# A change to a kernel

A Trainium2 kernel in Tile for eight cores. Each change is traced through the code before it is run; then its result is given, and at the end why.

## The inputs

From the reference program:

~~~python
D_MODEL = 2048
BATCH = 1
SEQ = 512
DEPTH = 2
N_MIXERS = 2
N_SSD_LAYERS = (DEPTH + 1) // 2
N_SB_LAYERS = DEPTH // 2
PLE_DIM = 256
SSD_EXPAND = 2
SSD_D_INNER = SSD_EXPAND * D_MODEL
SSD_HEAD_DIM = 64
SSD_N_HEADS = SSD_D_INNER // SSD_HEAD_DIM
SSD_N_GROUPS = 8
SSD_HEADS_PER_GROUP = SSD_N_HEADS // SSD_N_GROUPS
SSD_D_STATE = 128
SSD_D_CONV = 4
SSD_CHUNK = 128
SSD_CONV_DIM = SSD_D_INNER + 2 * SSD_N_GROUPS * SSD_D_STATE
SSD_IN_DIM = SSD_D_INNER + SSD_CONV_DIM + SSD_N_HEADS
SB_HEAD_DIM = 128
SB_N_HEADS = D_MODEL // SB_HEAD_DIM
SB_WIDTH = SB_N_HEADS * SB_HEAD_DIM
SB_QBLOCK = 128
NORM_EPS = 1e-6
GATED_NORM_EPS = 1e-5
kernel_name = "ssd_stickbreaking_interleaved_ple"
_drawn_inputs = setup_float32
def setup_float32(seed: int = 0) -> dict:
    key = jax.random.key(0)
    ks = jax.random.split(key, 24)
    f32 = jnp.float32
    nrm = lambda k, shape, sc: jax.random.normal(k, shape, f32) * sc
    dt0 = jnp.exp(jax.random.uniform(ks[7], (N_SSD_LAYERS, SSD_N_HEADS), f32)
                  * (math.log(0.1) - math.log(0.001)) + math.log(0.001))
    return {
        "x": nrm(ks[0], (BATCH, SEQ, D_MODEL), 1.0),
        "p": nrm(ks[1], (DEPTH, BATCH, SEQ, PLE_DIM), 1.0),
        "norm_w": 1.0 + nrm(ks[2], (DEPTH, D_MODEL), 0.02),
        "ssd_in_w": nrm(ks[3], (N_SSD_LAYERS, D_MODEL, SSD_IN_DIM), D_MODEL ** -0.5),
        "ssd_conv_w": nrm(ks[4], (N_SSD_LAYERS, SSD_D_CONV, SSD_CONV_DIM), SSD_D_CONV ** -0.5),
        "ssd_conv_b": nrm(ks[5], (N_SSD_LAYERS, SSD_CONV_DIM), 0.02),
        "ssd_dt_bias": dt0 + jnp.log(-jnp.expm1(-dt0)),
        "ssd_a_log": jnp.log(jax.random.uniform(ks[8], (N_SSD_LAYERS, SSD_N_HEADS), f32, 1.0, 16.0)),
        "ssd_d": 1.0 + nrm(ks[9], (N_SSD_LAYERS, SSD_N_HEADS), 0.02),
        "ssd_gnorm_w": 1.0 + nrm(ks[10], (N_SSD_LAYERS, SSD_D_INNER), 0.02),
        "ssd_out_w": nrm(ks[11], (N_SSD_LAYERS, SSD_D_INNER, D_MODEL), SSD_D_INNER ** -0.5),
        "sb_in_w": nrm(ks[12], (N_SB_LAYERS, D_MODEL, 4 * SB_WIDTH), D_MODEL ** -0.5),
        "sb_qn_w": 1.0 + nrm(ks[13], (N_SB_LAYERS, SB_HEAD_DIM), 0.02),
        "sb_kn_w": 1.0 + nrm(ks[14], (N_SB_LAYERS, SB_HEAD_DIM), 0.02),
        "sb_out_w": nrm(ks[15], (N_SB_LAYERS, SB_WIDTH, D_MODEL), SB_WIDTH ** -0.5),
        "ple_norm_w": 1.0 + nrm(ks[16], (DEPTH, D_MODEL), 0.02),
        "ple_gate_w": nrm(ks[17], (DEPTH, D_MODEL, D_MODEL), D_MODEL ** -0.5),
        "ple_proj_w": nrm(ks[18], (DEPTH, PLE_DIM, D_MODEL), 0.5 * PLE_DIM ** -0.5),
    }
def setup_float32(seed=0):
    import zlib
    import numpy as np
    out = dict(_drawn_inputs(seed))
    spreads = {}
    factors = {'ssd_conv_b': 2.789,
     'ssd_d': 5.352,
     'ssd_gnorm_w': 4.082,
     'sb_qn_w': 8.0,
     'sb_kn_w': 8.0,
     'ple_norm_w': 8.0}
    for name, (base, spread) in spreads.items():
        noise = np.random.default_rng([zlib.crc32(name.encode()), seed]).standard_normal(out[name].shape)
        drawn = base * np.exp(spread * noise) if base else spread * noise
        out[name] = __import__('jax').numpy.asarray(drawn.astype(out[name].dtype))
    for name, factor in factors.items():
        out[name] = (out[name] * factor).astype(out[name].dtype)
    return out
def setup_inputs():
    return {k: jnp.asarray(v).astype(jnp.bfloat16) for k, v in setup_float32(0).items()}
~~~

## The kernel

This version passes the check below. Lines that stand in the diff are not repeated here, as marked.

~~~python
from concourse import bass, mybir
from concourse.masks import make_identity
BF = mybir.dt.bfloat16
F32 = mybir.dt.float32
ACT = mybir.ActivationFunctionType
ALU = mybir.AluOpType
GROUPS = [list(range(8))]
NCH = 4
L = 128
D = 2048
KT = 16
EPS = 1e-6
GEPS = 1e-5
def input_shard_spec():
    ax = ("core_a", "core_b", "hbm")
    return {
        "x": (None, None, ax),
        "norm_w": (None, ax),
        "ssd_dt_bias": (None, ax),
        "ssd_a_log": (None, ax),
        "ssd_d": (None, ax),
        "ssd_gnorm_w": (None, ax),
        "ssd_out_w": (None, None, ax),
        "sb_out_w": (None, None, ax),
        "ple_norm_w": (None, ax),
        "ple_gate_w": (None, None, ax),
        "ple_proj_w": (None, None, ax),
    }
def bc_in(ap, n):
    p, m = ap.shape
    return ap.unsqueeze(2).to_broadcast([p, m, n])
def bc_mid(ap, n):
    p, m = ap.shape
    return ap.unsqueeze(1).to_broadcast([p, n, m])
def kernel(tc, ins, outs):
    nc = tc.nc
    ins = {k: v[tuple(slice(None) for _ in v.shape)] for k, v in ins.items()}
    V, S, P, T, SP = nc.vector, nc.scalar, nc.gpsimd, nc.tensor, nc.sync
    pid_sp = nc.sync.partition_id()
    pid_ac = nc.scalar.partition_id()
    x = ins["x"][0]
    in_w = ins["ssd_in_w"][0]
    sb_w = ins["sb_in_w"][0]
    out = outs[0][0]
    P0_cm = tc.tile_pool(name="keep", bufs=1)
    P0 = P0_cm.__enter__()
    work_cm = tc.tile_pool(name="work", bufs=2)
    work = work_cm.__enter__()
    ps_mm_cm = tc.tile_pool(name="psmm", bufs=4, space=bass.MemoryType.PSUM)
    ps_mm = ps_mm_cm.__enter__()
    ps_tp_cm = tc.tile_pool(name="pstp", bufs=2, space=bass.MemoryType.PSUM)
    ps_tp = ps_tp_cm.__enter__()
    ps_sm_cm = tc.tile_pool(name="pssm", bufs=2, space=bass.MemoryType.PSUM)
    ps_sm = ps_sm_cm.__enter__()
    def mm(shape):
        return ps_mm.tile(shape, F32, name="mm", tag="mm")
    def tpp(shape):
# ... lines 58 to 77 stand in the diff
    SL_bf = P0.tile([128, 128], BF, name="SL_bf")
    mats = P0.tile([128, 3, 128], F32, name="mats")
    nhalf = P0.tile([128, 8], F32, name="nhalf")
# ... lines 81 to 146 stand in the diff
    V.memset(mats[:], 1.0)
    V.memset(one_bf[:], 1.0)
    P.affine_select(out=mats[:, 0, :], in_=mats[:, 0, :], pattern=[[1, 128]], compare_op=ALU.is_ge, fill=0.0, base=0, channel_multiplier=-1)
    P.affine_select(out=mats[:, 1, :], in_=mats[:, 1, :], pattern=[[-1, 128]], compare_op=ALU.is_gt, fill=0.0, base=0, channel_multiplier=1)
    tps = tpp([128, 4])
    T.transpose(tps[:], nstage[:], ident[0:4, 0:4])
    V.tensor_copy(cols[:, 0:4], tps[:])
    def tapcol(t, j):
        i = CW + (4 * t + j if j < 4 else 16 + 4 * (j - 4) + t)
# ... lines 156 to 162 stand in the diff
    sems = iter(cc.sems)
    def bcast(dst, src, pat):
        sem = next(sems)
        inc = cc.remote_dma_broadcast_einops(dst, src, remote_sem=sem, repeat=pat)
        cc.wait_inc(sem, inc, acquire=[dst])
    def rstd_of(dst, src, n, scale, eps):
# ... lines 169 to 183 stand in the diff
        r = work.tile([128, 1], F32, name=nm, tag=nm, bufs=4)
        rstd_of(r[:], ssum[:], 1, scale, eps)
        return r
# ... lines 187 to 194 stand in the diff
    tps = tpp([128, 40])
    T.transpose(tps[:], stage[:], ident[0:40, 0:40])
    V.tensor_copy(cols[:, 4:44], tps[:])
    V.tensor_scalar(qk_w[:], cols[:, QN:QN + 1], cols[:, QN + 1:QN + 2], 128.0 ** -0.5, op0=ALU.mult, op1=ALU.mult)
# ... lines 199 to 225 stand in the diff
            V.scalar_tensor_tensor(dv[:, 0, c * 8:(c + 1) * 8], dtp[:, c, :], rx[c][:], rows24[:, 0:8], op0=ALU.mult, op1=ALU.add)
# ... lines 227 to 501 stand in the diff
~~~

## The check

Each version is built for the chip and then run in the instruction-level simulator with its race detector on. The run must end, and the outputs must be finite and agree with the reference within bounds. A version can fail by a data race, a semaphore race, a deadlock, NaN or inf, wrong values, a read of memory that it has not written, or a refusal by the build. The simulator fills memory that was never written with NaN and refuses most reads of bytes that still belong to an earlier tile. Tile gives a tile its slot at its first write; tiles of one tag take their slots in the order in which the code first writes them, while other ready work may be reordered; a deadlock over slots is found when the kernel is built.

## Change 1, to the kernel above

~~~diff
--- before.py
+++ after.py
@@ -58,20 +58,37 @@
         return ps_tp.tile(shape, BF, name="tp", tag="tp")
     def smp(shape):
         return ps_sm.tile(shape, F32, name="sm", tag="sm")
+    def f520(nm):
+        return work.tile([128, 520], F32, name=nm, tag="f520", bufs=5)
+    def b512(nm):
+        return work.tile([128, 512], BF, name=nm, tag="b512", bufs=8)
+    def f256(nm):
+        return work.tile([128, 256], F32, name=nm, tag="f256", bufs=4)
+    def b256(nm):
+        return work.tile([128, 256], BF, name=nm, tag="b256", bufs=5)
+    def heads(ap):
+        return ap.rearrange("p (h d) -> p h d", h=8)
     ygat = [P0.tile([128, 8, 4, L], BF, name=f"ygat{c}") for c in range(NCH)]
     agp = [P0.tile([128, 2, 8, 129], F32, name=f"agp{i}") for i in range(2)]
     agat = [agp[c // 2][:, c % 2] for c in range(NCH)]
-    bgat = [P0.tile([128, 8, 129], F32, name=f"bgat{c}") for c in range(NCH)]
+    bgat = [P0.tile([128, 8, 129], F32, name=f"bgat{c}")[:] for c in range(NCH)]
     ogat = [ygat[c][:, :, 0:2, :] for c in range(NCH)]
     W_out = P0.tile([128, 32, 256], BF, name="W_out")
     W_pr = P0.tile([128, 4, 256], BF, name="W_pr")
+    W_g0 = P0.tile([128, KT, 256], BF, name="W_g0")
+    W_x = P0.tile([128, KT, 512], BF, name="W_x")
+    W_bc = P0.tile([128, 2, KT, 128], BF, name="W_bc")
+    W_z = P0.tile([128, KT, 512], BF, name="W_z")
+    W_dt = P0.tile([128, KT, 8], BF, name="W_dt")
+    W_vg = W_x
+    W_qk = [P0.tile([128, 8, 512], BF, name="W_qk0")[:], W_bc[:].rearrange("p a k c -> p (a k c)").rearrange("p (k c) -> p k c", c=512)]
+    wz = W_z[:].rearrange("p k c -> p (k c)").rearrange("p (a k c) -> p a k c", a=2, c=256)
+    W_so, W_g1 = wz[:, 0], wz[:, 1]
     h = P0.tile([128, NCH, 256], F32, name="h")
+    p_sb = h[:].bitcast(BF).rearrange("p c (l f) -> p (c l) f", l=2)
     xs = P0.tile([128, NCH, 256], BF, name="xs")
     pph = P0.tile([128, 2 * NCH, 256], BF, name="pph")
-    W_g0 = P0.tile([128, KT, 256], BF, name="W_g0")
-    W_qk = [P0.tile([128, 8, 512], BF, name="W_qk0")]
     ident = P0.tile([128, 128], BF, name="ident")
-    identf = P0.tile([128, 128], F32, name="identf")
     one_bf = P0.tile([1, 128], BF, name="one_bf")
     qk_w = P0.tile([128, 1], F32, name="qk_w")
     U_bf = P0.tile([128, 128], BF, name="U_bf")
@@ -81,66 +98,83 @@
     halfc = P0.tile([128, 1], F32, name="halfc")
     cols = P0.tile([128, 64], F32, name="cols")
     rows24 = P0.tile([128, 24], F32, name="rows24")
-    A_cm = tc.tile_pool(name="ssd", bufs=1)
-    A = A_cm.__enter__()
-    W_x = A.tile([128, KT, 512], BF, name="W_x")
-    W_z = A.tile([128, KT, 512], BF, name="W_z")
-    W_b = A.tile([128, KT, 128], BF, name="W_b")
-    W_c = A.tile([128, KT, 128], BF, name="W_c")
-    W_dt = A.tile([128, KT, 8], BF, name="W_dt")
-    rb = A.tile([128, 512], F32, name="rb")
-    xpre = A.tile([128, 6, 515], BF, name="xpre")
-    dec = [A.tile([128, 8, 128], BF, name=f"dec{c}") for c in range(NCH)]
-    stf = A.tile([128, 512], F32, name="stf")
-    stage = A.tile([40, 128], BF, name="stage")
-    nstage = A.tile([4, 128], BF, name="nstage")
-    p_sb = h[:].bitcast(BF).rearrange("p c (l f) -> p (c l) f", l=2)
-    srow = A.tile([1, 24], BF, name="srow")
+    diagD = P0.tile([128, 4, 128], BF, name="diagD")
+    rb = P0.tile([128, 512], F32, name="rb")
+    xpre = P0.tile([128, 6, 259], BF, name="xpre")
+    dec = [P0.tile([128, 8, 128], BF, name=f"dec{c}") for c in range(NCH)]
+    stf = P0.tile([128, 512], F32, name="stf")
+    stage = P0.tile([40, 128], BF, name="stage")
+    nstage = P0.tile([4, 128], BF, name="nstage")
+    srow = P0.tile([1, 24], BF, name="srow")
+    dt = P0.tile([128, NCH * 8], F32, name="dt")
+    adt = P0.tile([128, NCH * 8], F32, name="adt")
+    ex = P0.tile([128, 3, NCH * 8], F32, name="ex")
+    dv = P0.tile([128, 4, NCH * 8], F32, name="dv")
+    ea = P0.tile([128, 8], F32, name="ea")
+    kT = P0.tile([128, 2, 512], BF, name="kT")
+    vv = P0.tile([128, NCH, 256], BF, name="vv")
+    order_cm = tc.manual_schedule(engines={mybir.EngineType.PE, mybir.EngineType.SP})
+    order_cm.__enter__()
     sbv = sb_w.rearrange("(k p) (j c) -> p k j c", p=128, j=4)
     cw, cb = ins["ssd_conv_w"][0], ins["ssd_conv_b"]
     NW0, NW1, PN, GN, CW, CB, QN = 0, 2, 4, 8, 12, 36, 42
     def row(c0, n):
         return stage[c0 - 4:c0 - 4 + n, :]
+    def load_x(q):
+        return SP.dma_start(
+            out=W_x[:, :, q * 256:(q + 1) * 256],
+            in_=in_w[:, bass.ds(pid_sp * 512 + 4096 + q * 256, 256)].rearrange("(k p) c -> p k c", p=128),
+        )
     SP.dma_start(out=xs[:], in_=x.rearrange("(c p) f -> p c f", p=128))
     S.dma_start(out=nstage[:], in_=ins["norm_w"].rearrange("l (k p) -> (l k) p", p=128))
     P.dma_start(out=srow[:, 0:8], in_=ins["ssd_dt_bias"])
     P.dma_start(out=srow[:, 8:16], in_=ins["ssd_a_log"])
     P.dma_start(out=srow[:, 16:24], in_=ins["ssd_d"])
-    SP.dma_start(out=W_b[:], in_=in_w[:, bass.ds(pid_sp * 128 + 8192, 128)].rearrange("(k p) c -> p k c", p=128))
+    SP.dma_start(out=row(PN, 4), in_=ins["ple_norm_w"].rearrange("l (k p) -> (l k) p", p=128))
+    SP.dma_start(out=row(GN, 4), in_=ins["ssd_gnorm_w"][0].rearrange("(k p) -> k p", p=128))
     for t in range(4):
         S.dma_start(out=row(CW + 4 * t, 4), in_=cw[t, bass.ds(pid_ac * 512, 512)].rearrange("(k p) -> k p", p=128))
     S.dma_start(out=row(CW + 16, 4), in_=cw[:, bass.ds(pid_ac * 128 + 4096, 128)])
     S.dma_start(out=row(CW + 20, 4), in_=cw[:, bass.ds(pid_ac * 128 + 5120, 128)])
-    SP.dma_start(out=W_c[:], in_=in_w[:, bass.ds(pid_sp * 128 + 9216, 128)].rearrange("(k p) c -> p k c", p=128))
-    S.dma_start(out=row(CB, 4), in_=cb[0, bass.ds(pid_ac * 512, 512)].rearrange("(k p) -> k p", p=128))
-    S.dma_start(out=row(CB + 4, 1), in_=cb[:, bass.ds(pid_ac * 128 + 4096, 128)])
-    S.dma_start(out=row(CB + 5, 1), in_=cb[:, bass.ds(pid_ac * 128 + 5120, 128)])
-    P.dma_start(out=row(PN, 4), in_=ins["ple_norm_w"].rearrange("l (k p) -> (l k) p", p=128))
-    P.dma_start(out=row(GN, 4), in_=ins["ssd_gnorm_w"][0].rearrange("(k p) -> k p", p=128))
-    P.dma_start(out=row(QN, 1), in_=ins["sb_qn_w"])
-    P.dma_start(out=row(QN + 1, 1), in_=ins["sb_kn_w"])
-    SP.dma_start(out=W_dt[:], in_=in_w[:, bass.ds(pid_sp * 8 + 10240, 8)].rearrange("(k p) c -> p k c", p=128))
-    for q in range(2):
-        SP.dma_start(
-            out=W_x[:, :, q * 256:(q + 1) * 256],
-            in_=in_w[:, bass.ds(pid_sp * 512 + 4096 + q * 256, 256)].rearrange("(k p) c -> p k c", p=128),
-        )
-    for q in range(2):
-        SP.dma_start(
-            out=W_z[:, q * 8:(q + 1) * 8, :],
-            in_=in_w[q * 1024:(q + 1) * 1024, bass.ds(pid_sp * 512, 512)].rearrange("(k p) c -> p k c", p=128),
-        )
-    for q in range(4):
-        SP.dma_start(
-            out=W_out[:, q * 8:(q + 1) * 8, :],
-            in_=ins["ssd_out_w"][0, q * 1024:(q + 1) * 1024, :].rearrange("(k p) c -> p k c", p=128),
-        )
-    SP.dma_start(out=W_pr[:], in_=ins["ple_proj_w"].rearrange("l (k p) c -> p (l k) c", p=128))
-    SP.dma_start(out=p_sb, in_=ins["p"].rearrange("l b (c q) f -> q (l b c) f", q=128))
-    for q in range(2):
-        SP.dma_start(out=W_g0[:, q * 8:(q + 1) * 8, :], in_=ins["ple_gate_w"][0, q * 1024:(q + 1) * 1024, :].rearrange("(k p) c -> p k c", p=128))
-    for j in range(2):
-        SP.dma_start(out=W_qk[0][:, :, j * 256:(j + 1) * 256], in_=sbv[:, 0:8, j, bass.ds(pid_sp * 256, 256)])
+    SP.dma_start(out=row(QN, 1), in_=ins["sb_qn_w"])
+    SP.dma_start(out=row(QN + 1, 1), in_=ins["sb_kn_w"])
+    SP.dma_start(out=row(CB, 4), in_=cb[0, bass.ds(pid_sp * 512, 512)].rearrange("(k p) -> k p", p=128))
+    SP.dma_start(out=row(CB + 4, 1), in_=cb[:, bass.ds(pid_sp * 128 + 4096, 128)])
+    SP.dma_start(out=row(CB + 5, 1), in_=cb[:, bass.ds(pid_sp * 128 + 5120, 128)])
+    load_x(0)
+    def load_rest(after):
+        d = SP.dma_start(out=W_dt[:], in_=in_w[:, bass.ds(pid_sp * 8 + 10240, 8)].rearrange("(k p) c -> p k c", p=128))
+        tc.add_manual_dep(d.ins, after.ins.name, mybir.DependencyInfo(mybir.DependencyClass.Sync, mybir.DependencyReason.DATA), reason="the gathers go first")
+        load_x(1)
+        for i in range(2):
+            SP.dma_start(out=W_bc[:, i], in_=in_w[:, bass.ds(pid_sp * 128 + 8192 + 1024 * i, 128)].rearrange("(k p) c -> p k c", p=128))
+        for q in range(2):
+            SP.dma_start(
+                out=W_z[:, q * 8:(q + 1) * 8, :],
+                in_=in_w[q * 1024:(q + 1) * 1024, bass.ds(pid_sp * 512, 512)].rearrange("(k p) c -> p k c", p=128),
+            )
+        for q in range(4):
+            SP.dma_start(
+                out=W_out[:, q * 8:(q + 1) * 8, :],
+                in_=ins["ssd_out_w"][0, q * 1024:(q + 1) * 1024, :].rearrange("(k p) c -> p k c", p=128),
+            )
+        SP.dma_start(out=W_pr[:], in_=ins["ple_proj_w"].rearrange("l (k p) c -> p (l k) c", p=128))
+        SP.dma_start(out=p_sb, in_=ins["p"].rearrange("l b (c q) f -> q (l b c) f", q=128))
+        for q in range(2):
+            SP.dma_start(out=W_g0[:, q * 8:(q + 1) * 8, :], in_=ins["ple_gate_w"][0, q * 1024:(q + 1) * 1024, :].rearrange("(k p) c -> p k c", p=128))
+        for j in range(2):
+            SP.dma_start(out=W_qk[0][:, :, j * 256:(j + 1) * 256], in_=sbv[:, 0:8, j, bass.ds(pid_sp * 256, 256)])
+    def load_vg():
+        for j in range(2):
+            SP.dma_start(out=W_vg[:, :, j * 256:(j + 1) * 256], in_=sbv[:, :, 2 + j, bass.ds(pid_sp * 256, 256)])
+    def load_k():
+        for j in range(2):
+            SP.dma_start(out=W_qk[1][:, :, j * 256:(j + 1) * 256], in_=sbv[:, 8:16, j, bass.ds(pid_sp * 256, 256)])
+    def load_tail():
+        for q in range(2):
+            SP.dma_start(out=W_so[:, q * 8:(q + 1) * 8, :], in_=ins["sb_out_w"][0, q * 1024:(q + 1) * 1024, :].rearrange("(k p) c -> p k c", p=128))
+        for q in range(2):
+            SP.dma_start(out=W_g1[:, q * 8:(q + 1) * 8, :], in_=ins["ple_gate_w"][1, q * 1024:(q + 1) * 1024, :].rearrange("(k p) c -> p k c", p=128))
     make_identity(nc, ident[:])
     V.memset(nhalf[:], -0.5)
     V.memset(halfc[:], 0.5)
@@ -156,7 +190,7 @@
         return cols[:, i:i + 1]
     cc_cm = tc.collective(
         replica_groups=GROUPS,
-        shared_outs=[t[:] for t in (*ygat, *agp, *bgat)],
+        shared_outs=[t[:] for t in (*ygat, *agp)] + bgat,
         sems=7 * NCH,
     )
     cc = cc_cm.__enter__()
@@ -169,15 +203,19 @@
         m = work.tile([128, 8], F32, name="rst", tag="rst", bufs=4)
         V.tensor_scalar(m[:, 0:n], src, scale, eps, op0=ALU.mult, op1=ALU.add)
         P.tensor_tensor(out=dst, in0=m[:, 0:n], in1=nhalf[:, 0:n], op=ALU.pow)
-    def send(src, sq, wcol, gat):
+    def send_pay(src, sq, wcol):
         pay = work.tile([128, 129], F32, name="pay", tag="pay", bufs=4)
-        junk = work.tile([128, 256], BF, name="junk4", tag="junk4")
+        junk = b256("junk")
         pt = tpp([128, 2, 128])
         for j in range(2):
             T.transpose(pt[:, j, :], src[:, j * 128:(j + 1) * 128], ident[:])
         S.activation(junk[:], sq, ACT.Square, accum_out=pay[:, 128:129])
-        V.tensor_tensor(pay[:, 0:128].bitcast(BF).rearrange("p (j t) -> p j t", j=2), pt[:], bc_in(cols[:, wcol:wcol + 2], 128), op=ALU.mult)
+        last = V.tensor_tensor(pay[:, 0:128].bitcast(BF).rearrange("p (j t) -> p j t", j=2), pt[:], bc_in(cols[:, wcol:wcol + 2], 128), op=ALU.mult)
+        return pay, last
+    def send(src, sq, wcol, gat):
+        pay, last = send_pay(src, sq, wcol)
         bcast(gat, pay[:], "R p f -> S p R f")
+        return last
     def recv_rstd(c, gat, scale, eps, nm):
         ssum = work.tile([128, 1], F32, name="ssum", tag="ssum")
         V.tensor_reduce(ssum[:], gat[c][:, :, 128:129].rearrange("p r o -> p (r o)"), axis=mybir.AxisListType.X, op=ALU.add)
@@ -187,8 +225,8 @@
     def hview(gat, c, kk):
         return gat[c][:, kk // 2, (kk % 2) * 64:(kk % 2) * 64 + 64].bitcast(BF)
     for c in range(NCH):
-        send(xs[:, c, :], xs[:, c, :], NW0, agat[c])
-    V.tensor_copy(identf[:], ident[:])
+        last = send(xs[:, c, :], xs[:, c, :], NW0, agat[c])
+    load_rest(last)
     V.tensor_copy(U_bf[:], mats[:, 0, :])
     V.tensor_copy(SL_bf[:], mats[:, 1, :])
     V.memset(xpre[:, :, 0:3], 0.0)
@@ -199,27 +237,23 @@
     rps = smp([128, 24])
     T.matmul(rps[:], lhsT=one_bf[:], rhs=srow[:], start=True, stop=True)
     V.tensor_copy(rows24[:], rps[:])
-    WA_cm = tc.tile_pool(name="ssdwork", bufs=2)
-    WA = WA_cm.__enter__()
+    for j in range(4):
+        P.tensor_tensor(out=diagD[:, j, :].rearrange("p (a d) -> p a d", a=2), in0=ident[:].rearrange("p (a d) -> p a d", a=2), in1=bc_in(rows24[:, 16 + 2 * j:18 + 2 * j], 64), op=ALU.mult)
     rx = []
-    for c in range(NCH):
+    def norm_rows(c):
         r = recv_rstd(c, agat, 1.0 / D, EPS, "rx")
         rx.append(r)
-        dg = work.tile([128, 128], F32, name="dg", tag="dg")
-        V.tensor_scalar(dg[:], identf[:], r[:], None, op0=ALU.mult)
+        dg = work.tile([128, 129], F32, name="dg", tag="pay", bufs=4)
+        V.tensor_scalar(dg[:, 0:128], ident[:], r[:], None, op0=ALU.mult)
         ps = smp([128, 128])
-        T.matmul(ps[:], lhsT=mats[:, 2, :], rhs=dg[:], start=True, stop=True)
+        T.matmul(ps[:], lhsT=mats[:, 2, :], rhs=dg[:, 0:128], start=True, stop=True)
         S.activation(rb[:, c * L:(c + 1) * L], ps[:], ACT.Copy)
     exp_box = []
     def after_exp(ins_):
         tc.add_manual_dep(ins_.ins, exp_box[-1].ins.name, mybir.DependencyInfo(mybir.DependencyClass.NoSync, mybir.DependencyReason.DATA), reason="act table order")
         return ins_
-    dt = A.tile([128, NCH * 8], F32, name="dt")
-    adt = A.tile([128, NCH * 8], F32, name="adt")
-    ex = A.tile([128, 3, NCH * 8], F32, name="ex")
     def decays():
         dtp = smp([128, NCH, 8])
-        dv = A.tile([128, 4, NCH * 8], F32, name="dv")
         for c in range(NCH):
             for k in range(KT):
                 T.matmul(dtp[:, c, :], lhsT=hview(agat, c, k), rhs=W_dt[:, k, :], start=(k == 0), stop=(k == KT - 1))
@@ -227,275 +261,361 @@
         S.activation(dv[:, 1, :], dv[:, 0, :], ACT.Abs)
         S.activation(dv[:, 2, :], dv[:, 1, :], ACT.Exp, scale=-1.0)
         S.activation(dv[:, 3, :], dv[:, 2, :], ACT.Ln, bias=1.0)
-        ea = A.tile([128, 8], F32, name="ea")
         S.activation(ea[:], rows24[:, 8:16], ACT.Exp)
         V.scalar_tensor_tensor(dt[:], dv[:, 0, :], 0.0, dv[:, 3, :], op0=ALU.max, op1=ALU.add)
         V.scalar_tensor_tensor(adt[:].rearrange("p (c h) -> p c h", c=NCH), dt[:].rearrange("p (c h) -> p c h", c=NCH), -1.0, bc_mid(ea[:], NCH), op0=ALU.mult, op1=ALU.mult)
+    def decay_cols():
         exs = smp([128, 3, NCH * 8])
         for i in range(3):
             T.matmul(exs[:, i, :], lhsT=mats[:, i, :], rhs=adt[:], start=True, stop=True)
         S.activation(ex[:], exs[:], ACT.Exp)
-        for c in range(NCH):
-            rh = WA.tile([128, 8, 128], BF, name="rh", tag="rh", bufs=1)
-            V.tensor_tensor(rh[:], bc_mid(U_bf[:], 8), bc_in(adt[:, c * 8:(c + 1) * 8], 128), op=ALU.mult)
-            for q in range(2):
-                sg = smp([128, 4, 128])
-                T.matmul(sg[:], lhsT=SL_bf[:], rhs=rh[:, q * 4:(q + 1) * 4, :], start=True, stop=True)
-                last = S.activation(dec[c][:, q * 4:(q + 1) * 4, :], sg[:], ACT.Exp)
+    def decay_mat(c):
+        rh = f520("rh")[:].bitcast(BF)[:, 0:1024]
+        rh3 = heads(rh)
+        (V if c % 2 else P).tensor_tensor(out=rh3, in0=bc_mid(U_bf[:], 8), in1=bc_in(adt[:, c * 8:(c + 1) * 8], 128), op=ALU.mult)
+        for q in range(2):
+            sg = smp([128, 4, 128])
+            T.matmul(sg[:], lhsT=SL_bf[:], rhs=rh3[:, q * 4:(q + 1) * 4, :], start=True, stop=True)
+            last = S.activation(dec[c][:, q * 4:(q + 1) * 4, :], sg[:], ACT.Exp)
         exp_box.append(last)
     xbc = {}
     zs = {}
     accs = {}
-    def xproj(hf, js):
+    def xproj(hf, j):
         t0 = hf * 256
         if hf not in xbc:
-            xbc[hf] = A.tile([128, 6, 256], BF, name="xbc", tag="xbc", bufs=2)
-        for j in js:
-            ps = mm([128, 256])
-            for k in range(KT):
-                w = W_x[:, k, j * 128:(j + 1) * 128] if j < 4 else (W_b if j == 4 else W_c)[:, k, :]
-                T.matmul(ps[:], lhsT=w, rhs=agp[hf][:, :, k // 2, (k % 2) * 64:(k % 2) * 64 + 64].bitcast(BF), start=(k == 0), stop=(k == KT - 1))
-            V.tensor_tensor(xpre[:, j, 3 + t0:3 + t0 + 256], ps[:], rb[:, t0:t0 + 256], op=ALU.mult)
-            acc = WA.tile([128, 256], F32, name="cacc", tag="cacc", bufs=3)
-            V.tensor_scalar(acc[:], xpre[:, j, 3 + t0:3 + t0 + 256], tapcol(3, j), cols[:, CB + j:CB + j + 1], op0=ALU.mult, op1=ALU.add)
-            for t in range(3):
-                V.scalar_tensor_tensor(acc[:], xpre[:, j, t0 + t:t0 + t + 256], tapcol(t, j), acc[:], op0=ALU.mult, op1=ALU.add)
-            accs[hf, j] = acc
-    def silus(hf, js):
-        for j in js:
-            after_exp(S.activation(xbc[hf][:, j, :], accs[hf, j][:], ACT.Silu))
+            xbc[hf] = work.tile([128, 6, 256], BF, name="xbc", tag="xbc", bufs=2)
+        ps = mm([128, 256])
+        for k in range(KT):
+            w = W_x[:, k, j * 128:(j + 1) * 128] if j < 4 else W_bc[:, j - 4, k, :]
+            T.matmul(ps[:], lhsT=w, rhs=agp[hf][:, :, k // 2, (k % 2) * 64:(k % 2) * 64 + 64].bitcast(BF), start=(k == 0), stop=(k == KT - 1))
+        if hf == 1:
+            V.tensor_copy(xpre[:, j, 0:3], xpre[:, j, 256:259])
+        V.tensor_tensor(xpre[:, j, 3:259], ps[:], rb[:, t0:t0 + 256], op=ALU.mult)
+        acc = f256("acc")
+        S.activation(acc[:], xpre[:, j, 3:259], ACT.Identity, scale=tapcol(3, j), bias=cols[:, CB + j:CB + j + 1])
+        for t in range(3):
+            V.scalar_tensor_tensor(acc[:], xpre[:, j, t:t + 256], tapcol(t, j), acc[:], op0=ALU.mult, op1=ALU.add)
+        accs[hf, j] = acc
+    def silu(hf, j):
+        after_exp(S.activation(xbc[hf][:, j, :], accs[hf, j][:], ACT.Silu))
     def zproj(c):
         ps = mm([128, 512])
         for k in range(KT):
             T.matmul(ps[:], lhsT=hview(agat, c, k), rhs=W_z[:, k, :], start=(k == 0), stop=(k == KT - 1))
-        z = A.tile([128, 512], BF, name="zs", tag="zs", bufs=2)
+        z = b512("z")
         after_exp(S.activation(z[:], ps[:], ACT.Silu, scale=rx[c][:]))
         zs[c] = z
-    def embed():
-        for lc in range(2 * NCH):
-            pp_ = tpp([128, 2, 128])
-            for j in range(2):
-                T.transpose(pp_[:, j, :], p_sb[:, lc, j * 128:(j + 1) * 128], ident[:])
-            pT = work.tile([128, 2, 128], BF, name="pT", tag="pT")
-            V.tensor_copy(pT[:], pp_[:])
-            ps = smp([128, 256])
-            for j in range(2):
-                T.matmul(ps[:], lhsT=pT[:, j, :], rhs=W_pr[:, (lc // NCH) * 2 + j, :], start=(j == 0), stop=(j == 1))
-            S.activation(pph[:, lc, :], ps[:], ACT.Copy, scale=0.5)
+    def embed(lc):
+        pp_ = tpp([128, 2, 128])
+        for j in range(2):
+            T.transpose(pp_[:, j, :], p_sb[:, lc, j * 128:(j + 1) * 128], ident[:])
+        pT = b256("pT")
+        S.activation(pT[:].rearrange("p (j t) -> p j t", j=2), pp_[:], ACT.Copy)
+        yield
+        ps = smp([128, 256])
+        for j in range(2):
+            T.matmul(ps[:], lhsT=pT[:, j * 128:(j + 1) * 128], rhs=W_pr[:, (lc // NCH) * 2 + j, :], start=(j == 0), stop=(j == 1))
+        S.activation(pph[:, lc, :], ps[:], ACT.Copy, scale=0.5)
+        yield
+    stb = {}
     def scan_chunk(c):
         hf, o = c // 2, (c % 2) * 128
         xb = xbc[hf]
         dt_c = dt[:, c * 8:(c + 1) * 8]
+        sp = smp([128, 128])
+        T.matmul(sp[:], lhsT=xb[:, 4, o:o + 128], rhs=xb[:, 5, o:o + 128], start=True, stop=True)
         pt = tpp([128, 5, 128])
         for j in range(5):
             T.transpose(pt[:, j, :], xb[:, j, o:o + 128], ident[:])
-        ptx = pt[:, 0:4, :].rearrange("p j (a d) -> p (j a) d", a=2)
-        xdt = WA.tile([128, 8, 64], BF, name="xdt", tag="xdt")
-        V.tensor_tensor(xdt[:], ptx, bc_in(dt_c, 64), op=ALU.mult)
-        xd = WA.tile([128, 8, 64], BF, name="xd", tag="xd", bufs=1)
-        V.tensor_tensor(xd[:], ptx, bc_in(rows24[:, 16:24], 64), op=ALU.mult)
-        sp = smp([128, 128])
-        T.matmul(sp[:], lhsT=xb[:, 4, o:o + 128], rhs=xb[:, 5, o:o + 128], start=True, stop=True)
-        sm_ = WA.tile([128, 128], BF, name="scm", tag="scm")
-        V.tensor_tensor(sm_[:], sp[:], U_bf[:], op=ALU.mult)
+        scm = b256("scm")
+        V.tensor_tensor(scm[:, 0:128], sp[:], U_bf[:], op=ALU.mult)
         M = dec[c]
-        V.tensor_tensor(M[:], dec[c][:], bc_mid(sm_[:], 8), op=ALU.mult)
+        V.tensor_tensor(M[:], dec[c][:], bc_mid(scm[:, 0:128], 8), op=ALU.mult)
+        xdt = b512("xdt")
+        V.tensor_tensor(heads(xdt[:]), pt[:, 0:4, :].rearrange("p j (a d) -> p (j a) d", a=2), bc_in(dt_c, 64), op=ALU.mult)
+        if c < NCH - 1:
+            Bt = b256("Bt")
+            S.activation(Bt[:, 0:128], pt[:, 4, :], ACT.Copy)
+            xde = b512("xde")
+            P.tensor_tensor(out=heads(xde[:]), in0=heads(xdt[:]), in1=bc_in(ex[:, 1, c * 8:(c + 1) * 8], 64), op=ALU.mult)
+            if c > 0:
+                P.tensor_tensor(out=heads(stf[:]), in0=heads(stf[:]), in1=bc_in(ex[:, 2, c * 8:(c + 1) * 8], 64), op=ALU.mult)
+        yield
         yd = mm([128, 512])
-        T.matmul(yd[:], lhsT=ident[:], rhs=xd[:].rearrange("p h d -> p (h d)"), start=True, stop=False, skip_group_check=True)
+        for j in range(4):
+            T.matmul(yd[:, j * 128:(j + 1) * 128], lhsT=xb[:, j, o:o + 128], rhs=diagD[:, j, :], start=(j == 0), stop=False, skip_group_check=True)
         for hh in range(8):
-            T.matmul(yd[:, hh * 64:(hh + 1) * 64], lhsT=M[:, hh, :], rhs=xdt[:, hh, :], start=False, stop=(hh == 7), skip_group_check=True)
-        y = WA.tile([128, 512], F32, name="y", tag="y")
+            T.matmul(yd[:, hh * 64:(hh + 1) * 64], lhsT=M[:, hh, :], rhs=xdt[:, hh * 64:(hh + 1) * 64], start=False, stop=(hh == 7), skip_group_check=True)
+        y = b512("y")
         if c > 0:
             yo = mm([128, 512])
             T.matmul(yo[:], lhsT=xb[:, 5, o:o + 128], rhs=stb[c][:], start=True, stop=True)
-            t1 = y[:].rearrange("p (h d) -> p h d", h=8)
-            V.tensor_tensor(t1, yo[:].rearrange("p (h d) -> p h d", h=8), bc_in(ex[:, 0, c * 8:(c + 1) * 8], 64), op=ALU.mult)
-            V.tensor_tensor(y[:], y[:], yd[:], op=ALU.add)
-            V.tensor_tensor(y[:], y[:], zs[c][:], op=ALU.mult)
+            t1 = f520("t1")[:, 0:512]
+            V.tensor_tensor(heads(t1), heads(yo[:]), bc_in(ex[:, 0, c * 8:(c + 1) * 8], 64), op=ALU.mult)
+            V.tensor_tensor(t1, t1, yd[:], op=ALU.add)
+            V.tensor_tensor(y[:], t1, zs[c][:], op=ALU.mult)
         else:
             V.tensor_tensor(y[:], yd[:], zs[c][:], op=ALU.mult)
+        yn = b512("yn")
+        gss = work.tile([128, 1], F32, name="gss", tag="gss")
+        S.activation(yn[:], y[:], ACT.Square, accum_out=gss[:])
+        rg = work.tile([128, 1], F32, name="rg", tag="rg")
+        rstd_of(rg[:], gss[:], 1, 1.0 / 512, GEPS)
+        V.tensor_scalar(yn[:], y[:], rg[:], None, op0=ALU.mult)
+        yield
         if c < NCH - 1:
-            Bt = WA.tile([128, 128], BF, name="Bt", tag="Bt")
-            S.activation(Bt[:], pt[:, 4, :], ACT.Copy)
-            xde = WA.tile([128, 8, 64], BF, name="xde", tag="xde", bufs=1)
-            V.tensor_tensor(xde[:], xdt[:], bc_in(ex[:, 1, c * 8:(c + 1) * 8], 64), op=ALU.mult)
             cs = mm([128, 512])
-            T.matmul(cs[:], lhsT=Bt[:], rhs=xde[:].rearrange("p h d -> p (h d)"), start=True, stop=True)
+            T.matmul(cs[:], lhsT=Bt[:, 0:128], rhs=xde[:], start=True, stop=True)
+            nb = b512("stb")
             if c == 0:
+                S.activation(nb[:], cs[:], ACT.Copy)
                 V.tensor_copy(stf[:], cs[:])
             else:
-                V.tensor_tensor(stf[:].rearrange("p (h d) -> p h d", h=8), stf[:].rearrange("p (h d) -> p h d", h=8), bc_in(ex[:, 2, c * 8:(c + 1) * 8], 64), op=ALU.mult)
                 V.tensor_tensor(stf[:], stf[:], cs[:], op=ALU.add)
-            nb = WA.tile([128, 512], BF, name="stb", tag="stb")
-            S.activation(nb[:], stf[:], ACT.Copy)
+                S.activation(nb[:], stf[:], ACT.Copy)
             stb[c + 1] = nb
-        yn = WA.tile([128, 512], BF, name="yn", tag="yn", bufs=1)
-        gss = WA.tile([128, 1], F32, name="gss", tag="gss")
-        S.activation(yn[:], y[:], ACT.Square, accum_out=gss[:])
-        rg = WA.tile([128, 1], F32, name="rg", tag="rg")
-        rstd_of(rg[:], gss[:], 1, 1.0 / 512, GEPS)
-        V.tensor_scalar(yn[:], y[:], rg[:], None, op0=ALU.mult)
+        yield
         pt2 = tpp([128, 4, 128])
         for j in range(4):
             T.transpose(pt2[:, j, :], yn[:, j * 128:(j + 1) * 128], ident[:])
-        yp = WA.tile([128, 4, 128], BF, name="yp", tag="yp")
-        V.tensor_tensor(yp[:], pt2[:], bc_in(cols[:, GN:GN + 4], 128), op=ALU.mult)
-        bcast(ygat[c][:], yp[:], "R p b t -> S p R b t")
-    stb = {}
+        yp = b512("yp")[:].rearrange("p (j t) -> p j t", j=4)
+        V.tensor_tensor(yp, pt2[:], bc_in(cols[:, GN:GN + 4], 128), op=ALU.mult)
+        bcast(ygat[c][:], yp, "R p b t -> S p R b t")
+        yield
     def send_h(c, wcol, gat):
-        hb = work.tile([128, 256], BF, name="hb", tag="hb")
+        hb = b256("hb")
         V.tensor_copy(hb[:], h[:, c, :])
-        send(hb[:], h[:, c, :], wcol, gat[c][:] if not isinstance(gat[c], bass.AP) else gat[c])
+        yield
+        send(hb[:], h[:, c, :], wcol, gat[c])
+        yield
     def out_proj0(c):
         ps = mm([128, 256])
         for kk in range(32):
             T.matmul(ps[:], lhsT=ygat[c][:, kk // 4, kk % 4, :], rhs=W_out[:, kk, :], start=(kk == 0), stop=(kk == 31))
         V.tensor_tensor(h[:, c, :], ps[:], xs[:, c, :], op=ALU.add)
-        send_h(c, PN, agat)
+        yield from send_h(c, PN, agat)
     def gate(c, layer, W_g):
         rh = recv_rstd(c, agat, 4.0 / D, 4.0 * EPS, "rgate")
         ps = mm([128, 256])
         for kk in range(KT):
             T.matmul(ps[:], lhsT=hview(agat, c, kk), rhs=W_g[:, kk, :], start=(kk == 0), stop=(kk == KT - 1))
-        th = work.tile([128, 256], F32, name="th", tag="th")
+        th = f256("th")
         after_exp(S.activation(th[:], ps[:], ACT.Tanh, scale=rh[:]))
         V.scalar_tensor_tensor(th[:], th[:], 1.0, pph[:, layer * NCH + c, :], op0=ALU.add, op1=ALU.mult)
         return th
     def gate0(c):
         th = gate(c, 0, W_g0)
         V.tensor_tensor(h[:, c, :], h[:, c, :], th[:], op=ALU.add)
-        send_h(c, NW1, bgat)
-    xproj(0, (4, 5))
-    decays()
-    silus(0, (4, 5))
-    for j in range(4):
-        xproj(0, (j,))
-        silus(0, (j,))
-    zproj(0)
-    zproj(1)
-    scan_chunk(0)
-    scan_chunk(1)
-    for j in (4, 5, 0, 1, 2, 3):
-        xproj(1, (j,))
-        silus(1, (j,))
-    zproj(2)
-    zproj(3)
-    embed()
-    scan_chunk(2)
-    out_proj0(0)
-    scan_chunk(3)
-    out_proj0(1)
-    WA_cm.__exit__(None, None, None)
-    A_cm.__exit__(None, None, None)
-    B_cm = tc.tile_pool(name="sb", bufs=1, reuse_waits="tile")
-    B = B_cm.__enter__()
-    W_qk.append(B.tile([128, 8, 512], BF, name="W_qk1"))
-    W_vg = B.tile([128, KT, 512], BF, name="W_vg")
-    W_so = B.tile([128, KT, 256], BF, name="W_so")
-    W_g1 = B.tile([128, KT, 256], BF, name="W_g1")
-    kT = B.tile([128, 2, 512], BF, name="kT")
-    vv = B.tile([128, NCH, 256], BF, name="vv")
-    for j in range(2):
-        SP.dma_start(out=W_qk[1][:, :, j * 256:(j + 1) * 256], in_=sbv[:, 8:16, j, bass.ds(pid_sp * 256, 256)])
-    for j in range(2):
-        SP.dma_start(out=W_vg[:, :, j * 256:(j + 1) * 256], in_=sbv[:, :, 2 + j, bass.ds(pid_sp * 256, 256)])
-    SP.dma_start(out=W_so[:], in_=ins["sb_out_w"][0].rearrange("(k p) c -> p k c", p=128))
-    SP.dma_start(out=W_g1[:], in_=ins["ple_gate_w"][1].rearrange("(k p) c -> p k c", p=128))
-    qTs, gss_ = {}, {}
+        yield from send_h(c, NW1, bgat)
+    qTs, gsl = {}, {}
     def in_proj1(c):
         r = recv_rstd(c, bgat, 1.0 / D, EPS, "rsb")
         qk = mm([128, 512])
+        for kk in range(KT):
+            T.matmul(qk[:], lhsT=hview(bgat, c, kk), rhs=W_qk[kk // 8][:, kk % 8, :], start=(kk == 0), stop=(kk == KT - 1))
+        ss4 = work.tile([128, 4], F32, name="ss4", tag="ss4")
+        junk = b512("junk5")
+        for i in range(4):
+            S.activation(junk[:, i * 128:(i + 1) * 128], qk[:, i * 128:(i + 1) * 128], ACT.Square, scale=r[:], accum_out=ss4[:, i:i + 1])
+        r4 = work.tile([128, 4], F32, name="r4", tag="r4")
+        rstd_of(r4[:], ss4[:], 4, 1.0 / 128, EPS)
+        V.tensor_scalar(r4[:], r4[:], r[:], None, op0=ALU.mult)
+        qkn = b512("qkn")
+        V.tensor_tensor(qkn[:].rearrange("p (i d) -> p i d", i=4), qk[:].rearrange("p (i d) -> p i d", i=4), bc_in(r4[:], 128), op=ALU.mult)
+        yield
         vg = mm([128, 512])
         for kk in range(KT):
-            T.matmul(qk[:], lhsT=hview(bgat, c, kk), rhs=W_qk[kk // 8][:, kk % 8, :], start=(kk == 0), stop=(kk == KT - 1))
-        for kk in range(KT):
             T.matmul(vg[:], lhsT=hview(bgat, c, kk), rhs=W_vg[:, kk, :], start=(kk == 0), stop=(kk == KT - 1))
-        ss4 = B.tile([128, 4], F32, name="ss4", tag="ss4", bufs=2)
-        junk = B.tile([128, 128], BF, name="junk5", tag="junk5", bufs=2)
-        for i in range(4):
-            S.activation(junk[:], qk[:, i * 128:(i + 1) * 128], ACT.Square, scale=r[:], accum_out=ss4[:, i:i + 1])
-        r4 = B.tile([128, 4], F32, name="r4", tag="r4", bufs=2)
-        rstd_of(r4[:], ss4[:], 4, 1.0 / 128, EPS)
-        V.tensor_scalar(r4[:], r4[:], r[:], None, op0=ALU.mult)
-        qkn = B.tile([128, 4, 128], BF, name="qkn", tag="qkn", bufs=2)
-        V.tensor_tensor(qkn[:], qk[:].rearrange("p (i d) -> p i d", i=4), bc_in(r4[:], 128), op=ALU.mult)
+        S.activation(vv[:, c, :], vg[:, 0:256], ACT.Copy, scale=r[:])
+        gs = f256("gs")
+        S.activation(gs[:], vg[:, 256:512], ACT.Silu, scale=r[:])
+        gsl[c] = gs
+        yield
         pt = tpp([128, 4, 128])
         for i in range(4):
-            T.transpose(pt[:, i, :], qkn[:, i, :], ident[:])
-        qT = B.tile([128, 2, 128], BF, name="qT", tag="qT", bufs=2)
-        V.tensor_scalar(qT[:], pt[:, 0:2, :], qk_w[:], None, op0=ALU.mult)
+            T.transpose(pt[:, i, :], qkn[:, i * 128:(i + 1) * 128], ident[:])
+        qT = b256("qT")
+        V.tensor_scalar(qT[:].rearrange("p (i t) -> p i t", i=2), pt[:, 0:2, :], qk_w[:], None, op0=ALU.mult)
         V.tensor_copy(kT[:, :, c * L:(c + 1) * L], pt[:, 2:4, :])
         qTs[c] = qT
-        S.activation(vv[:, c, :], vg[:, 0:256], ACT.Copy, scale=r[:])
-        gs = B.tile([128, 256], F32, name="gs", tag="gs", bufs=2)
-        S.activation(gs[:], vg[:, 256:512], ACT.Silu, scale=r[:])
-        gss_[c] = gs
+        yield
     def attend(c):
         Wd = (c + 1) * L
         po = smp([128, 256])
+        atts = []
         for hd in range(2):
             sc = mm([128, 512])
-            T.matmul(sc[:, 0:Wd], lhsT=qTs[c][:, hd, :], rhs=kT[:, hd, 0:Wd], start=True, stop=True)
-            th = B.tile([128, 512], F32, name="ath", tag="ath", bufs=2)
+            T.matmul(sc[:, 0:Wd], lhsT=qTs[c][:, hd * 128:(hd + 1) * 128], rhs=kT[:, hd, 0:Wd], start=True, stop=True)
+            th = f520("ath")
             S.activation(th[:, 0:Wd], sc[:, 0:Wd], ACT.Tanh, scale=0.5)
             P.affine_select(out=th[:, Wd - 128:Wd], in_=th[:, Wd - 128:Wd], pattern=[[-1, 128]], compare_op=ALU.is_gt, fill=-1.0, base=0, channel_multiplier=1)
-            om = B.tile([128, 512], F32, name="om", tag="om", bufs=2)
+            om = f520("om")
             V.tensor_scalar(om[:, 0:Wd], th[:, 0:Wd], -1.0, 1.0, op0=ALU.mult, op1=ALU.add)
-            cp = B.tile([128, 520], F32, name="cp", tag="cp", bufs=2)
-            V.memset(cp[:, Wd:Wd + 1], 1.0)
-            V.tensor_tensor_scan(cp[:, 0:Wd][:, ::-1], om[:, 0:Wd][:, ::-1], halfc[:].to_broadcast([128, Wd]), 1.0, op0=ALU.mult, op1=ALU.mult)
-            att = B.tile([128, 512], BF, name="att", tag="att", bufs=2)
-            V.scalar_tensor_tensor(att[:, 0:Wd], th[:, 0:Wd], 1.0, cp[:, 1:Wd + 1], op0=ALU.add, op1=ALU.mult)
+            V.memset(om[:, Wd:Wd + 1], 1.0)
+            V.tensor_tensor_scan(om[:, 0:Wd][:, ::-1], om[:, 0:Wd][:, ::-1], halfc[:].to_broadcast([128, Wd]), 1.0, op0=ALU.mult, op1=ALU.mult)
+            att = b512("att")
+            V.scalar_tensor_tensor(att[:, 0:Wd], th[:, 0:Wd], 1.0, om[:, 1:Wd + 1], op0=ALU.add, op1=ALU.mult)
+            atts.append(att)
+        yield
+        aTs = []
+        for hd in range(2):
             pt = tpp([128, 4, 128])
             for b in range(c + 1):
-                T.transpose(pt[:, b, :], att[:, b * 128:(b + 1) * 128], ident[:])
-            aT = B.tile([128, 4, 128], BF, name="aT", tag="aT", bufs=2)
+                T.transpose(pt[:, b, :], atts[hd][:, b * 128:(b + 1) * 128], ident[:])
+            aT = b512("aT")[:].rearrange("p (b t) -> p b t", b=4)
             S.activation(aT[:, 0:c + 1, :], pt[:, 0:c + 1, :], ACT.Copy, scale=0.5)
+            aTs.append(aT)
+            yield
+        for hd in range(2):
             for b in range(c + 1):
-                T.matmul(po[:, hd * 128:(hd + 1) * 128], lhsT=aT[:, b, :], rhs=vv[:, b, hd * 128:(hd + 1) * 128], start=(b == 0), stop=(b == c))
-        og = B.tile([128, 256], BF, name="og", tag="og", bufs=2)
-        V.tensor_tensor(og[:], po[:], gss_[c][:], op=ALU.mult)
+                T.matmul(po[:, hd * 128:(hd + 1) * 128], lhsT=aTs[hd][:, b, :], rhs=vv[:, b, hd * 128:(hd + 1) * 128], start=(b == 0), stop=(b == c))
+        og = b256("og")
+        V.tensor_tensor(og[:], po[:], gsl[c][:], op=ALU.mult)
+        yield
         pt = tpp([128, 2, 128])
         for j in range(2):
             T.transpose(pt[:, j, :], og[:, j * 128:(j + 1) * 128], ident[:])
-        op_ = B.tile([128, 2, 128], BF, name="opay", tag="opay", bufs=2)
-        V.tensor_copy(op_[:], pt[:])
-        bcast(ogat[c], op_[:], "R p b t -> S p R b t")
+        op_ = b256("opay")[:].rearrange("p (j t) -> p j t", j=2)
+        V.tensor_copy(op_, pt[:])
+        bcast(ogat[c], op_, "R p b t -> S p R b t")
+        yield
     def out_proj1(c):
         ps = mm([128, 256])
         for kk in range(KT):
             T.matmul(ps[:], lhsT=ogat[c][:, kk // 2, kk % 2, :], rhs=W_so[:, kk, :], start=(kk == 0), stop=(kk == KT - 1))
         V.tensor_tensor(h[:, c, :], h[:, c, :], ps[:], op=ALU.add)
-        send_h(c, PN + 2, agat)
+        yield from send_h(c, PN + 2, agat)
     def gate1(c):
         th = gate(c, 1, W_g1)
-        fp = B.tile([128, 128], F32, name="fp", tag="fp", bufs=2)
-        V.tensor_tensor(fp[:].bitcast(BF), h[:, c, :], th[:], op=ALU.add)
+        fp = work.tile([128, 129], F32, name="fp", tag="pay", bufs=4)[:, 0:128]
+        V.tensor_tensor(fp.bitcast(BF), h[:, c, :], th[:], op=ALU.add)
         dst = bgat[c][:, :, 0:128]
-        bcast(dst, fp[:], "R p f -> S p R f")
+        bcast(dst, fp, "R p f -> S p R f")
         SP.dma_start(out=out[c * L:(c + 1) * L, :].rearrange("p (r f) -> p r f", r=8), in_=dst.bitcast(BF))
-    gate0(0)
-    out_proj0(2)
-    gate0(1)
-    in_proj1(0)
-    out_proj0(3)
-    gate0(2)
-    attend(0)
-    in_proj1(1)
-    gate0(3)
-    attend(1)
-    in_proj1(2)
-    out_proj1(0)
-    attend(2)
-    in_proj1(3)
-    out_proj1(1)
-    gate1(0)
-    attend(3)
-    out_proj1(2)
-    gate1(1)
-    out_proj1(3)
-    gate1(2)
-    gate1(3)
+        yield
+    def xz(hf, j):
+        xproj(hf, j)
+        silu(hf, j)
+    sc = [None] * NCH
+    o0, g0, i1, at, o1, g1 = ([f(c) for c in range(NCH)] for f in (out_proj0, gate0, in_proj1, attend, out_proj1, gate1))
+    em = [embed(lc) for lc in range(2 * NCH)]
+    def start_scan(c):
+        sc[c] = scan_chunk(c)
+        next(sc[c])
+    norm_rows(0)
+    norm_rows(1)
+    xproj(0, 0)
+    xproj(0, 1)
+    norm_rows(2)
+    norm_rows(3)
+    decays()
+    xproj(0, 2)
+    decay_cols()
+    decay_mat(0)
+    decay_mat(1)
+    xproj(0, 3)
+    decay_mat(2)
+    decay_mat(3)
+    for j in range(4):
+        silu(0, j)
+    xz(0, 4)
+    xz(0, 5)
+    zproj(0)
+    start_scan(0)
+    start_scan(1)
+    zproj(1)
+    next(sc[0])
+    next(sc[0])
+    xz(1, 0)
+    next(sc[1])
+    next(sc[1])
+    xz(1, 1)
+    next(sc[0])
+    xz(1, 2)
+    next(sc[1])
+    xz(1, 3)
+    load_vg()
+    xz(1, 4)
+    xz(1, 5)
+    load_k()
+    for lc in range(2 * NCH):
+        next(em[lc])
+        if lc:
+            next(em[lc - 1])
+    next(em[7])
+    next(o0[0])
+    zproj(2)
+    next(o0[0])
+    start_scan(2)
+    start_scan(3)
+    next(o0[1])
+    next(sc[2])
+    next(sc[2])
+    next(o0[1])
+    zproj(3)
+    load_tail()
+    next(g0[0])
+    next(sc[3])
+    next(sc[3])
+    next(sc[2])
+    next(g0[0])
+    next(g0[1])
+    next(sc[3])
+    next(g0[1])
+    next(i1[0])
+    next(i1[0])
+    next(o0[2])
+    next(i1[0])
+    next(o0[2])
+    next(at[0])
+    next(o0[3])
+    next(o0[3])
+    next(i1[1])
+    next(at[0])
+    next(at[0])
+    next(g0[2])
+    next(at[0])
+    next(i1[1])
+    next(at[0])
+    next(g0[2])
+    next(g0[3])
+    next(i1[1])
+    next(g0[3])
+    next(i1[2])
+    next(at[1])
+    next(i1[2])
+    next(at[1])
+    next(at[1])
+    next(i1[3])
+    next(at[1])
+    next(i1[2])
+    next(at[1])
+    next(at[2])
+    next(i1[3])
+    next(i1[3])
+    next(at[3])
+    next(o1[0])
+    next(o1[0])
+    next(at[2])
+    next(at[2])
+    next(o1[1])
+    next(at[2])
+    next(o1[1])
+    next(at[3])
+    next(at[3])
+    next(at[2])
+    next(at[3])
+    next(g1[0])
+    next(at[3])
+    next(g1[1])
+    next(o1[2])
+    next(o1[2])
+    next(o1[3])
+    next(o1[3])
+    next(g1[2])
+    next(g1[3])
+    order_cm.__exit__(None, None, None)
     cc_cm.__exit__(None, None, None)
-    for cm in (B_cm, ps_sm_cm, ps_tp_cm, ps_mm_cm, work_cm, P0_cm):
+    for cm in (ps_sm_cm, ps_tp_cm, ps_mm_cm, work_cm, P0_cm):
         cm.__exit__(None, None, None)
~~~

### Trace

1. Hunks in order.
- Head: `work` helpers `f520` (5 slots), `b512` (8), `f256` (4), `b256` (5). Pools `ssd`, `ssdwork` and `sb` go, and their tiles move to `P0`. Aliases: `W_vg` on `W_x`, `W_qk[1]` on `W_bc`, `W_so`/`W_g1` on `W_z`, `p_sb` on `h`. `xpre` shrinks to 259 columns. New `diagD`.
- `manual_schedule` fixes PE and SP order. Loads are split into `load_x`, `load_rest`, `load_vg`, `load_k`, `load_tail`.
- `send` is split; `load_rest(last)` gets a Sync edge.
- `norm_rows` replaces a loop, and `dg` uses tag `pay`.
- `decays` is split into `decays`, `decay_cols`, `decay_mat`.
- `xproj`, `silu`, `zproj`, `embed` are reworked. `scan_chunk` and the later stages become generators.
- The tail is a hand-written list of `next` calls.

2. Weight aliases. Is `W_x` overwritten while still needed? `load_vg()` comes after `xz(1, 3)`; the last reads of `W_x` are j=3 of half 1, since j=4 and 5 read `W_bc`. `load_k()` follows `xz(1, 5)`. `load_tail()` follows `zproj(3)`, the last reader of `W_z`. The reads precede the writes in the code and Tile adds the waits. `W_qk[1]` holds 2·16·128 = 4096 elements, equal to 8·512. These close.

3. `p_sb` on `h`. `em[0]..em[7]` each get two `next` calls, the last being `next(em[7])` before `next(o0[0])`. Both transposes of each p column block therefore come before the first `V.tensor_tensor(h[:, c, :], ...)`. The 4·256 float32 of `h` give 2048 bf16 elements, and the 8·256 of `p_sb` match. Closed.

4. `xpre` with 259 columns. Half 0 writes 3:259 behind zeros in 0:3. Half 1 first copies 256:259 to 0:3, then overwrites 3:259. Those three columns are the last inputs of half 0, so the convolution history is right. Taps t=0..2 read t..t+256, at most column 258. Closed.

5. `diagD`. The GpSimd operands are `ident`, `rows24` and `diagD`, all SBUF, and `rows24` is copied out just above. The block is diag(D) for 128 channels, so `xb[:, j].T @ diagD[:, j]` gives x·D per channel. In `yd`, only j=0 has `start`. It clears the bank's bits and later blocks with clear bits overwrite, as the Trainium skill's PSUM page states; the eight per-head matmuls then add. Closed.

6. Slots of `b512`. The writes run z0, xdt0, xde0, xdt1, xde1, z1, y0, yn0: eight tiles. The ninth, stb1, needs one of these slots to be free again, for example z0's, and z0 was last read by y0. Next y1 takes xdt0 (read by `yd` of chunk 0), yn1 takes xde0 (read by `cs`), stb2 takes xdt1, and yp0 takes xde1. Each last reader comes earlier in PE order. In the attention tail, junk2 and qkn2 need slots that earlier tiles have left; qkn0 is finished in the third part of `i1[0]`. The last two, `aT` of chunk 3, take junk3 and qkn3, finished by `next(i1[3])`. No cycle.

7. Other tags. `f256`: four `acc` tiles are open before the first `silu`, exactly four slots, and their silus wait only for `exp_box[-1]` from `decay_mat(3)`, which needs none of this tag. `f520`: `rh` and `t1` are short-lived, and an attend takes four. `b256`: qT0 is read by `at[0]` at its first part, before five later tiles have been written. `po` is first written in the fourth part of attend, so it holds no `sm` slot earlier. No deadlock is found.

8. Generator order against data, in `scan_chunk`. Part 1 runs to the first yield, part 2 to the gated normalisation, part 3 does the state, part 4 sends. `stb[1]` is set in part 3 of chunk 0, and the calls `next(sc[0])` twice precede `next(sc[1])` twice, so the Python lookup `stb[c][:]` succeeds. Similarly `stb[2]` and `stb[3]`.

9. Does `stf` follow the same order? Its accesses are:
- part 1, c in 1..2: `P.tensor_tensor(out=heads(stf[:]), in0=heads(stf[:]), in1=bc_in(ex[:, 2, ...], 64), op=ALU.mult)`
- part 3, c=0: `V.tensor_copy(stf[:], cs[:])`
- part 3, c=1 and 2: `V.tensor_tensor(stf[:], stf[:], cs[:], op=ALU.add)`

The list calls `start_scan(0)` and `start_scan(1)`, then `zproj(1)`, then `next(sc[0])` twice. Thus part 1 of chunk 1 is emitted before part 3 of chunk 0. At c=1 the condition `if c > 0:` holds inside `if c < NCH - 1:`, so GpSimd multiplies `stf` in place.

10. Is anything written to `stf` before that? It is `P0.tile([128, 512], F32, name="stf")` with one slot. The memsets touch `nhalf`, `halfc`, `mats`, `one_bf` and `xpre[:, :, 0:3]`; none touches `stf`. The scan functions are the only writers, and chunk 0 writes it only in part 3. The multiply at c=1 is therefore the first access, and it reads all 512 columns of never-written bytes, which the simulator holds as NaN. Program order makes the later `tensor_copy` wait behind this operation, so no schedule repairs it.

11. Consequence beyond the read: the copy of chunk 0 then overwrites the NaN product, so the final outputs need not carry NaN. Chunk 1 then adds `cs` to an undecayed state, making `stb[2]` wrong: S0 + S1 instead of S0·decay + S1. Chunk 2's scaling in `start_scan(2)` comes after part 3 of chunk 1 and is in place. Only the c=1 decay is misplaced.

12. Remaining places. Attend: `om[:, Wd:Wd + 1]` is set to 1.0 and reaches column 512 of 520, so the shifted read `om[:, 1:Wd + 1]` is covered. `gate1` reads `h` and `th` after the second part of each `o1`. `dg` has 129 columns but uses 0:128 throughout, so column 128 is not read.

13. Weighing. The aliases, tags and slots close. The `stf` multiply of chunk 1 ahead of chunk 0's first write is certain on every schedule and is met before any wrong output value. Expected failure: a read of never-written memory. It could instead be reported as NaN on the way, and if neither were caught, the missing decay would leave wrong values in chunk 2.

Verdict before the run: it reads memory that it has not written, or goes out of bounds (chance of passing: 4 in 100).

### Result

The version read memory that it had not written, or went out of bounds.

~~~text
concourse.bass_interp.WorkerFailure: Worker process crashed during simulation: 1 (exit code 1), 2 (exit code 1), 3 (exit code 1), 4 (exit code 1), 5 (exit code 1), 6 (exit code 1), 7 (exit code 1), 8 (exit code 1)
Worker 1 raised RuntimeError: Attempt to read data for sbuf tensor stf_151 (id: 44) accessed memory that's uninitialized
(The other workers' errors are in this exception's `raised`, and on stderr.)
~~~

## Trying a fix

Steps 9 and 10 found it: worker 1's uninitialized `stf_151` (id 44) is the tile `stf`, read by chunk 1's part-1 decay. The decay must follow the previous chunk's state write. Part 3, just before the addition of `cs`, supplies that for chunks 1 and 2.

~~~diff
--- before.py
+++ after.py
@@ -340,6 +340,4 @@
             xde = b512("xde")
             P.tensor_tensor(out=heads(xde[:]), in0=heads(xdt[:]), in1=bc_in(ex[:, 1, c * 8:(c + 1) * 8], 64), op=ALU.mult)
-            if c > 0:
-                P.tensor_tensor(out=heads(stf[:]), in0=heads(stf[:]), in1=bc_in(ex[:, 2, c * 8:(c + 1) * 8], 64), op=ALU.mult)
         yield
         yd = mm([128, 512])
@@ -373,4 +371,5 @@
                 V.tensor_copy(stf[:], cs[:])
             else:
+                P.tensor_tensor(out=heads(stf[:]), in0=heads(stf[:]), in1=bc_in(ex[:, 2, c * 8:(c + 1) * 8], 64), op=ALU.mult)
                 V.tensor_tensor(stf[:], stf[:], cs[:], op=ALU.add)
                 S.activation(nb[:], stf[:], ACT.Copy)
~~~

Part 3 of chunk 0 now writes `stf` first, and each later chunk decays it before adding `cs`. The patch adds no tile and leaves PE and SP order alone; `cs` may hold one of four `mm` slots while GpSimd multiplies, but that multiply needs no later matmul. The generator calls and the eight `b512` slots recount cleanly. The main remaining risk is a later fault, in the rewritten attention or shared buffers, that the early stop hid. Chance of passing: 88 in 100.

The patched version passed the check.

The run confirms that, with the decay moved, the check passes; the patched version was not run on a chip. The patch cures the fault at its place. It gives up the early decay of chunk 2, whose part-1 place was already right. In the forecast, "each later chunk decays it" is too wide: only chunks 1 and 2 do, since chunk 3 skips that branch. No other printed place shows the slip.

## Why change 1 failed

The rule that decides is Tile's: it derives dependencies from traced order, so a read traced before the first write never waits for it. Before the change, each `scan_chunk(c)` was traced whole, chunk 0 first, and the decay stood after `cs`.

On a chip the stale product would be overwritten by the copy, but chunk 0's state would then reach `stb[2]` without chunk 1's decay, so the numbers would be wrong (not run).

The trace in hindsight. Steps 9 and 10 decided it, and the result settles that read; step 11's consequence was not run.

Step 6 says "Next y1 takes xdt0 (read by `yd` of chunk 0), yn1 takes xde0". This is unsupported rather than shown false: the order of the writes is right, but which of the 8 slots of `b512` each tile takes follows only if slots are reused oldest first, which is an assumption about the allocator. Step 6's "The last two, `aT` of chunk 3, take junk3 and qkn3" rests on the same assumption. Step 7 closes the other tags without a full count of `b256`. The patched version passes the check with the same tiles, so neither left a build deadlock.

Step 1's "their tiles move to `P0`" is false for many of them: `xbc`, `z`, the tiles of `ssdwork` that remain and most small tiles of `sb` go to `work`, and `W_vg`, `W_so`, `W_g1` and `W_qk[1]` become aliases. Step 9's list of accesses omits one read, `S.activation(nb[:], stf[:], ACT.Copy)` in part 3 for c = 1 and 2; it comes after the faulty multiply and changes nothing. Step 10's list of memsets leaves out `V.memset(om[:, Wd:Wd + 1], 1.0)` in `attend`; that one does not touch `stf` either, so its conclusion stands.

To carry over. When a stage is split into generator parts and interleaved by a hand-written call list, follow each buffer carried from one chunk to the next through that list, and confirm that each chunk's write is traced before the next chunk's in-place update.
